# Two transformer layer stacks with attention branches, an FFN and routed experts

A Trainium2 kernel in Tile, and a series of changes to it. Each change is traced through the code, then its result is given.

The kernel runs `DEPTH` layers of `first_layer` and then `DEPTH` layers of `second_layer` over 256 tokens kept in `self.x`. Projections load weight blocks by DMA into `ring` tiles, split them into high and low F32R parts in `HL` tiles, and accumulate three matmuls per product in PSUM tiles of tag `acc`. In `experts`, tokens are routed with one-hot tiles, `expert_pass` gathers them, runs eight groups of four experts and adds the scattered result to `self.x`, while the generator `embed` places gate and embedding matmuls between the groups. Expert weights pass through a rotation of `ring`, `HL`, `hH` and `hL` tiles chosen by `weights`, and a conditional loop handles experts that receive more than `CAP` tokens. Tile derives the semaphores from the reads and writes, each pool's slots bound what is live, and `issue_after` adds further order on one engine.

## The inputs

The reference program's inputs, by name, type and shape:

~~~text
x: float32 [1, 256, 1024]
attn_norm_g: float32 [2, 1024]
w_in: float32 [2, 1024, 4768]
mla_q_norm_g: float32 [2, 256]
mla_w_uq: float32 [2, 256, 768]
mla_kv_norm_g: float32 [2, 128]
mla_w_ukv: float32 [2, 128, 1024]
mla_q_head_g: float32 [2, 96]
mla_k_head_g: float32 [2, 96]
gqa_q_head_g: float32 [2, 64]
gqa_k_head_g: float32 [2, 64]
pool_w: float32 [2, 4, 128, 128]
pool_scale: float32 [2, 512]
w_branch_mla: float32 [2, 512, 1024]
w_branch_gqa: float32 [2, 512, 1024]
w_branch_pool: float32 [2, 512, 1024]
w_out: float32 [2, 1024, 1024]
ffn_norm_g: float32 [2, 1024]
ffn_w_up: float32 [2, 1024, 5632]
ffn_conv_w: float32 [2, 3, 5632]
ffn_conv_b: float32 [2, 5632]
ffn_w_down: float32 [2, 2816, 1024]
p_2: float32 [2, 1, 256, 256]
positions_2: int32 [1, 256]
w_in_2: float32 [2, 1024, 5704]
diff_lambda_2: float32 [2, 4, 64]
diff_subln_g_2: float32 [2, 128]
w_branch_diff_2: float32 [2, 512, 1024]
w_branch_dsa_2: float32 [2, 512, 1024]
w_out_2: float32 [2, 1024, 1024]
ln1_g_2: float32 [2, 1024]
ln1_b_2: float32 [2, 1024]
w_route_group_2: float32 [2, 1024, 4]
b_route_group_2: float32 [2, 4]
w_route_expert_2: float32 [2, 1024, 32]
b_route_expert_2: float32 [2, 32]
w_exp_gate_2: float32 [2, 4, 8, 1024, 256]
w_exp_up_2: float32 [2, 4, 8, 1024, 256]
w_exp_down_2: float32 [2, 4, 8, 256, 1024]
w_ple_2: float32 [2, 256, 1024]
w_ple_gate_2: float32 [2, 1024, 1024]
ln2_g_2: float32 [2, 1024]
ln2_b_2: float32 [2, 1024]
~~~

## The kernel

This version passes the check below. Parts that the changes do not touch are left out, as marked.

~~~python
import math
from contextlib import ExitStack, nullcontext
import numpy as np
import concourse.bass as bass
import concourse.tile as tile
from concourse import mybir
F32 = mybir.dt.float32
F32R = mybir.dt.float32r
I32 = mybir.dt.int32
AF = mybir.ActivationFunctionType
ALU = mybir.AluOpType
AX = mybir.AxisListType
PSUM = bass.MemoryType.PSUM
P = 128
S = 256
D = 1024
DEPTH = 2
DFF = 2816
EPS = 1e-6
LN_EPS = 1e-5
NEG = -1e30
ALPHA = (2 * DEPTH) ** 0.25
CAP = 32
TOPK = 64
C_ID, C_CM, C_TRI, C_IOTA, C_THR = 0, 128, 512, 640, 672
C_CCM, C_SSM, C_CCG, C_SSG, C_INVF, C_EDGE, C_OWN = 680, 744, 808, 936, 1064, 1080, 1144
C_N = 1148
T_AN, T_FN, T_PS, T_CW, T_CB, T_QN, T_KVN, T_SUB, T_LG, T_LB = 0, 8, 16, 20, 152, 196, 198, 199, 200, 208
T_N = 216
R_QH, R_QHS, R_KH, R_KHS, R_GQ, R_GQS, R_GK, R_GKS, R_LAM, R_BR = 0, 96, 128, 224, 256, 320, 384, 448, 512, 768
R_N = 804
WIDE = {"w_in": (D, 4768), "mla_w_uq": (256, 768), "mla_w_ukv": (128, 1024), "w_branch_mla": (512, D),
# ... lines 33 to 35 left out
BLOCKS = {n: [(0, D, 2)] for n in ("w_out", "w_out_2", "ffn_w_down")}
# ... lines 37 to 43 left out
class Merge:
    def __init__(self, net, xf, w_gate, c0, branches, order):
        self.net, self.xf, self.wg, self.c0, self.br, self.order = net, xf, w_gate, c0, branches, order
        self.g, self.m, self.parts = {}, [None, None], None
    def gate(self, b, cb):
        def f():
            net = self.net
            g = self.g[b, cb] = net.big([P, 4, S], name="gate")
            def done(j, ps):
                net.nc.scalar.activation(g[:, 2 * j:2 * j + 2], ps, AF.Tanh, scale=0.5)
            net.proj_feat(self.xf, self.wg, 8, self.c0 + 1024 * b + 512 * cb, done)
        return f
    def add(self, b, cb):
        def f():
            net = self.net
            nc = net.nc
            w, o = self.br[b]
            first, last = b == self.order[0], b == self.order[-1]
            if first:
                self.m[cb] = net.big([P, 4, S], name="m")
            if last and self.parts is None:
                self.parts = net.new_h()
            def done(j, ps):
                g = self.g[b, cb][:, 2 * j:2 * j + 2]
# ... lines 68 to 72 left out
                nc.vector.scalar_tensor_tensor(u, g, 1.0, ps, op0=ALU.add, op1=ALU.mult)
                nc.gpsimd.tensor_add(m, m, u)
                if last:
                    hh, ll = (p[:, 4 * cb + 2 * j:4 * cb + 2 * j + 2] for p in self.parts)
                    nc.scalar.activation(hh, m, AF.Copy, scale=0.5)
                    nc.vector.scalar_tensor_tensor(ll, m, 0.5, hh.bitcast(F32), op0=ALU.mult, op1=ALU.subtract)
            net.proj_feat(lambda k: (o[0][:, k], o[1][:, k]), w, 4, 512 * cb, done)
        return f
class Net:
    def __init__(self, ctx, tc, ins, out, ring=6, hl=4, nb4=13, dbg=None):
        self.tc, self.nc, self.i, self.out, self.dbg = tc, tc.nc, ins, out, dbg or {}
        pool = lambda name, bufs, **k: ctx.enter_context(tc.tile_pool(name=name, bufs=bufs, **k))
        self.cp = pool("cp", 1)
        self.ring = pool("ring", ring)
        self.hl = pool("hl", hl)
        self.b4 = pool("b4", nb4)
        self.b2 = pool("b2", 10)
        self.xp = pool("xp", 1)
        self.tp = pool("tp", 2)
        self.acc = pool("acc", 4, space=PSUM)
        self.w = pool("w", 4, space=PSUM)
        self.n = 0
        self.nev = 0
        self.pts = {}
        self.n_ring, self.n_hl = ring, hl
        self.ahead = []
        self.todo = []
    def nm(self, s):
        self.n += 1
        return f"{s}_{self.n}"
    def big(self, shape, dt=F32, name="b"):
        return self.b4.tile(shape, dt, tag="b4", name=self.nm(name))
    def tmp(self, tag, shape, dt=F32, bufs=None):
        return self.tp.tile(shape, dt, tag=tag, name=self.nm(tag), **({"bufs": bufs} if bufs else {}))
    def small(self, shape):
        n = math.prod(shape[1:]) * 4
        assert n in (256, 512)
        return self.tmp(f"s{n}", shape, bufs={256: 7, 512: 10}[n])
    def t2(self, shape, dt=F32):
        return self.b2.tile(shape, dt, tag="b2", name=self.nm("t2"))
    def pacc(self):
        return self.acc.tile([P, 512], F32, tag="acc", name=self.nm("acc"))
    def pw(self):
        return self.w.tile([P, 512], F32, tag="w", name=self.nm("w"))
    def load_raw(self, src, shape):
        t = self.ring.tile([P, 2048], F32, tag="ring", name=self.nm("ring"))
        v = t[:, :shape[0] * shape[1]]
        self.nc.sync.dma_start(v if len(src.shape) == 2 else v.rearrange("p (a b) -> p a b", a=shape[0]), src)
        return v.rearrange("p (a b) -> p a b", a=shape[0])
    def load(self, src):
        if self.ahead:
            want, v = self.ahead.pop(0)
            assert want == src, (want, src)
            return v
        return self.load_raw(self.block(src), src[2::2])
    def block(self, src):
        (name, l), k0, nk, c0, n = src
        rows, cols = WIDE[name]
        assert (c0, n, nk) in BLOCKS[name], (name, c0, n, nk)
        at = (l * cols + c0) * rows + k0 * P * n
        ap = self.i[name]
        return bass.AP(tensor=ap.tensor, offset=ap.offset + at, ap=[[nk * n, P], [1, nk * n]])
    def load_ahead(self, srcs):
        for src in srcs:
            self.ahead.append((src, self.load_raw(self.block(src), src[2::2])))
    def new_parts(self):
        t = self.hl.tile([P, 2, 1024], F32R, tag="HL", name=self.nm("HL"))
        return t[:, 0], t[:, 1]
    def unit(self, src):
# ... lines 142 to 144 left out
        out = []
        step = -(-a // -(-a * per // 1024))
        for k in range(0, a, step):
            m = min(step, a - k)
            hv, lv = (t[:, :m * per].rearrange("p (a b) -> p a b", a=m) for t in self.new_parts())
            nc.scalar.copy(hv, v[:, k:k + m])
# ... lines 151 to 153 left out
    def mm3(self, out, a, b, start, stop):
        mm = self.nc.tensor.matmul
        mm(out, a[0], b[0], start=start, stop=False)
        mm(out, a[0], b[1], start=False, stop=False)
        mm(out, a[1], b[0], start=False, stop=stop)
    def flush(self):
        todo, self.todo = self.todo, []
        for f in todo:
            f()
    def proj_tok(self, xs, w, nk, c0, n, done):
        acc = [self.pacc() for _ in range(2)]
        step = min(4, nk)
        for k0 in range(0, nk, step):
            u = self.unit((w, k0, step, c0, n))
            for t in range(2):
                for k in range(step):
                    self.mm3(acc[t][:, :n], xs(k0 + k, t), u[k], k0 + k == 0, k0 + k == nk - 1)
        self.flush()
        for t in range(2):
            done(t, acc[t])
    def proj_feat(self, x, w, nk, c0, done):
        n = 2048 // nk
        for c in range(0, 512, n):
            u = self.unit((w, 0, nk, c0 + c, n))
            for j in range(n // 256):
                ps = self.pacc()
                self.feat_pair(ps, x, u, 256 * j)
                self.flush()
                done((c + 256 * j) // 256, ps.rearrange("p (a b) -> p a b", a=2))
    def feat_pair(self, ps, x, u, c, cut=1):
        n = S // cut
        for t in range(cut):
            for f in range(2):
                for k in range(len(u)):
                    wt = [part[:, c + f * P:c + (f + 1) * P] for part in u[k]]
                    self.mm3(ps[:, f * S + t * n:f * S + (t + 1) * n], wt, [v[:, t * n:(t + 1) * n] for v in x(k)],
                             k == 0, k == len(u) - 1)
    def proj_full(self, xs, srcs, nu, done):
        acc = [[self.pacc() for _ in range(2)] for _ in range(2)]
        for i in range(nu - 2):
            self.full_step(acc, xs, srcs, [i], nu)
        self.full_step(acc, xs, srcs, [nu - 2, nu - 1], nu)
        for t in range(2):
            for c in range(2):
                done(t, c, acc[t][c])
    def full_step(self, acc, xs, srcs, steps, nu):
        us = [self.unit(srcs(i)) for i in steps]
        for t in range(2):
            for i, u in zip(steps, us):
                for c in range(2):
                    for k in range(2):
                        wt = [part[:, c * 512:(c + 1) * 512] for part in u[k]]
                        self.mm3(acc[t][c], xs(2 * i + k, t), wt, i == 0 and k == 0, i == nu - 1 and k == 1)
# ... lines 207 to 218 left out
    def new_h(self):
        h = self.xp.tile([P, 8, S], F32R, tag="hH", name=self.nm("hH"))
        lo = self.xp.tile([P, 8, S], F32R, tag="hL", name=self.nm("hL"))
        return h, lo
# ... lines 223 to 256 left out
    def setup(self):
        nc, i = self.nc, self.i
        c = self.c = self.cp.tile([P, C_N], F32, name="const")
        self.x = self.xp.tile([P, 2, D], F32, name="x")
        self.ft = self.cp.tile([P, DEPTH, T_N], F32, name="ft")
# ... lines 262 to 268 left out
        self.ones = self.cp.tile([P, P], F32, name="ones")
        nc.gpsimd.memset(self.ones, 1.0)
        self.half = self.cp.tile([P, 8], F32, name="half")
        nc.gpsimd.memset(self.half, -0.5)
    def bcast_row(self, dst, src, start, n):
        self.nc.sync.dma_start(dst, bass.AP(tensor=src.tensor, offset=src.offset + start, ap=[[0, P], [1, n]]))
    def row_params(self, l):
        r = self.cp.tile([P, R_N], F32, tag="rows", name=self.nm("rows"))
        self.bcast_row(r, self.i["rows"], l * R_N, R_N)
        return r
# ... lines 279 to 305 left out
    def normalise(self, pr, su, causal):
        nc = self.nc
        r = self.tmp("r", [P, 2], bufs=4)
        nc.vector.reciprocal(r, su)
        for t in range(2):
            sl = (slice(0, P) if t == 0 else slice(P, P + S)) if causal else slice(t * S, t * S + S)
            nc.vector.tensor_scalar(pr[:, sl], pr[:, sl], r[:, t:t + 1], None, op0=ALU.mult)
# ... lines 313 to 328 left out
    def rsqrt(self, dst, src, eps):
        nc = self.nc
        nc.gpsimd.tensor_scalar(dst, src, eps, None, op0=ALU.add)
        nc.gpsimd.tensor_tensor(dst, dst, self.half[:, :dst.shape[-1]], op=ALU.pow)
    def evac(self, dst, src):
        self.nev += 1
        if self.nev % 2:
            self.nc.scalar.copy(dst, src)
        else:
            self.nc.vector.tensor_copy(dst, src)
# ... lines 339 to 350 left out
    def weave(*gens):
        seqs = [list(g) for g in gens]
        order = sorted(((i + 0.5) / len(s), n, i) for n, s in enumerate(seqs) for i in range(len(s)))
        for _, n, i in order:
            seqs[n][i]()
    def first_layer(self, l):
# ... lines 357 to 365 left out
        def tables(cc, ss, n, g, gs):
            t1 = self.small([P, 2, n])
            t2 = self.small([P, 2, n])
            for o, cols, r in ((t1, cc, g), (t2, ss, gs)):
                nc.gpsimd.tensor_mul(o, v3(c[:, cols:cols + 2 * n], 2), rows[:, None, r:r + n].to_broadcast([P, 2, n]))
            return t1, t2
# ... lines 372 to 380 left out
        def rope(dst, src, tab, t, nh, half, bt, add):
            t1, t2 = tab
            bc = lambda ap: ap[:, None, :].to_broadcast([P, nh, ap.shape[-1]])
            nc.vector.tensor_mul(dst, src, bc(t1[:, t]))
            nc.vector.tensor_mul(bt[:, :, :half], src[:, :, half:], bc(t2[:, t, :half]))
            nc.vector.tensor_mul(bt[:, :, half:], src[:, :, :half], bc(t2[:, t, half:]))
            add(dst, dst, bt)
# ... lines 388 to 403 left out
            def f():
                for j in range(2):
                    nc.tensor.transpose(pq[:, j * S + t * P:j * S + (t + 1) * P], cn[:, j * P:(j + 1) * P], self.ident)
                nc.tensor.transpose(pkv[:, t * P:(t + 1) * P], cn[:, 256:384], self.ident)
                if t == 1:
                    mla_parts()
# ... lines 410 to 412 left out
        def mla_parts():
            self.to_parts([cH[:, j] for j in range(2)], [cL[:, j] for j in range(2)],
                          [pq[:, j * S:(j + 1) * S] for j in range(2)], [ft[:, T_QN + j:T_QN + j + 1] for j in range(2)])
            self.to_parts(cH[:, 2], cL[:, 2], pkv[:, :S], ft[:, T_KVN:T_KVN + 1])
# ... lines 417 to 421 left out
        def sumsq(src, n, d, dst):
            sq = self.t2([P, 512])
            s3 = v3(sq[:, :n * d], n)
            nc.scalar.activation(s3, src, AF.Square)
            nc.vector.reduce_sum(dst, s3, axis=AX.X)
# ... lines 427 to 438 left out
            def f():
                tr = self.pw()
                for j in range(4):
                    nc.tensor.transpose(tr[:, j * P:(j + 1) * P], q[:, j * P:(j + 1) * P], self.ident)
                self.evac(gqT[:, :, t * P:(t + 1) * P], v3(tr, 4))
# ... lines 444 to 455 left out
            def f():
                tr = self.pw()
                nc.tensor.transpose(tr[:, :P], q.rearrange("p a b -> p (a b)"), self.ident)
                self.evac(gkT[:, t * P:(t + 1) * P], tr[:, :P])
# ... lines 460 to 467 left out
        def head_T(dst, src, t):
            def f():
                tr = self.pw()
                for j in range(4):
                    nc.tensor.transpose(tr[:96, j * P:(j + 1) * P], src[:, j], self.ident)
                self.evac(dst[:, :, t * P:(t + 1) * P], v3(tr[:96], 4))
            self.todo.append(f)
# ... lines 475 to 512 left out
        def pool_in():
            nc.gpsimd.memset(pa[:, :, 0:8], 0.0)
            nc.gpsimd.memset(pa[:, :, 264:272], 0.0)
            def done(j, ps):
                self.evac(pa[:, 2 * j:2 * j + 2, 8:264], ps)
            self.proj_feat(xf, w_in, 8, 1184, done)
# ... lines 519 to 554 left out
        def gqa_head(h):
# ... lines 556 to 564 left out
            return f
        def alloc(parts, name):
            return lambda: parts.extend(self.big([P, 4, S], F32R, name) for _ in range(2))
        mg = Merge(self, xf, w_in, 1696, [(("w_branch_mla", l), om), (("w_branch_gqa", l), og),
# ... lines 569 to 586 left out
        def done(t, cb, ps):
            xv = self.x[:, t, cb * 512:(cb + 1) * 512]
            if alpha is None:
                nc.vector.tensor_add(xv, xv, ps)
            else:
                nc.vector.scalar_tensor_tensor(xv, xv, alpha, ps, op0=ALU.mult, op1=ALU.add)
        self.proj_full(lambda k, t: (mh[:, k, t * P:(t + 1) * P], ml[:, k, t * P:(t + 1) * P]),
                       lambda u: (w, 2 * u, 2, 0, D), 4, done)
    def ffn(self, l):
# ... lines 596 to 603 left out
        def up(j):
# ... lines 605 to 626 left out
            parts[j] = a
        def down(*js):
            def xs(k, t):
                a = parts[k // 2]
                return a[:, 0, k % 2, t * P:(t + 1) * P], a[:, 1, k % 2, t * P:(t + 1) * P]
            self.full_step(acc, xs, lambda j: (w_dn, 2 * j, 2, 0, D), js, nb)
# ... lines 633 to 641 left out
    def dump(self, name, l, t):
        key = f"{name}{l}"
        if key in self.dbg:
            self.nc.sync.dma_start(self.dbg[key], t.bitcast(F32) if t.dtype == F32R else t)
    @staticmethod
    def lam_init(l):
        return 0.8 - 0.6 * math.exp(-0.3 * l)
    def rotations(self):
# ... lines 650 to 671 left out
        self.cc2 = self.cp.tile([P, 2, 16], F32, name="cc2")
        self.ss2 = self.cp.tile([P, 2, 16], F32, name="ss2")
# ... lines 674 to 676 left out
        self.gsub = self.cp.tile([P, DEPTH, 1], F32, name="gsub")
# ... lines 678 to 681 left out
    def second_layer(self, l, out=None):
# ... lines 683 to 713 left out
        def idx_a(t, ps):
            rope(iq[t][:, :5], v3(ps[:, :320], 5), t, 5)
# ... lines 716 to 766 left out
                def f():
                    tr = self.pw()
                    for j in range(4):
                        nc.tensor.transpose(tr[:, j * P:(j + 1) * P], q[:, j * P:(j + 1) * P], self.ident)
                    self.evac(dst[:, :, t * P:(t + 1) * P], v3(tr, 4))
# ... lines 772 to 774 left out
        def values(name, c0):
            dst = self.big([P, 2, 512], name=name)
            self.proj_tok(xs, w_in, 8, c0, 512, lambda t, ps: self.evac(dst[:, t], ps))
            return dst
        T = {}
# ... lines 780 to 786 left out
        ya, yb = [], []
        def alloc(parts, name):
            return lambda: parts.extend(self.big([P, 4, S], F32R, name) for _ in range(2))
        def diff_head(h):
            def f():
# ... lines 792 to 800 left out
                for t in range(2):
                    nc.vector.scalar_tensor_tensor(pr[0][:, sls[t]], pr[1][:, sls[t]], r[:, t:t + 1], pr[0][:, sls[t]],
                                                   op0=ALU.mult, op1=ALU.add)
                pt = self.probs_T(pr[0], True)
                ps = self.pw()
                vv = lambda k: T["dv"][:, k, h * P:(h + 1) * P]
                nc.tensor.matmul(ps[:, :P], pt[:, :P], vv(0), start=True, stop=True)
                nc.tensor.matmul(ps[:, P:S], pt[:, P:S], vv(0), start=True, stop=False)
                nc.tensor.matmul(ps[:, P:S], pt[:, S:S + P], vv(1), start=False, stop=True)
                ss = self.tmp("dss", [P, 2], bufs=2)
                rs = self.tmp("drs", [P, 2], bufs=2)
# ... lines 812 to 818 left out
                for t in range(2):
                    nc.vector.tensor_scalar(o[:, t * P:(t + 1) * P], ps[:, t * P:(t + 1) * P], rs[:, t:t + 1], None,
                                            op0=ALU.mult)
                tr = self.pw()
                for t in range(2):
                    nc.tensor.transpose(tr[:, t * P:(t + 1) * P], o[:, t * P:(t + 1) * P], self.ident)
                self.to_parts(ya[0][:, h], ya[1][:, h], tr[:, :S], self.gsub[:, l])
            return f
        def dsa_head(h):
            def f():
                b, j = 64 * (h % 2), h // 2
                pr, su = self.softmax_T(lambda t: T["sq"][b:b + 64, j, t * P:(t + 1) * P],
                                        lambda n: T["sk"][b:b + 64, j, :n], 0.125, mb)
                self.normalise(pr, su, True)
                self.pts[h % 2] = self.probs_T(pr, True)
                if h % 2:
                    self.pair_out(self.pts, [lambda k, n=n: T["sv"][:, k, 64 * n:64 * n + 64] for n in (h - 1, h)],
                                  True, yb[0][:, j], yb[1][:, j])
            return f
        mg = Merge(self, xf, w_in, 3656, [(("w_branch_diff_2", l), ya), (("w_branch_dsa_2", l), yb)], (0, 1))
# ... lines 839 to 846 left out
        self.early, self.slot = [], 0
        self.early = [self.weights(src) for src in [self.gate_embed(l)[:, 2 * n * D:2 * (n + 1) * D] for n in range(2)]
                      + [self.expert("gate", l, 0)]]
        self.residual(*mg.parts, w_out, ALPHA)
        self.dump("sr", l, self.x)
        nxt = [(("w_in_2", l + 1), k0, 4, c0, n) for c0, n in ((3072, 320), (3392, 264), (0, 512)) for k0 in (0, 4)][:5]
        self.experts(l, rows, lambda: self.load_ahead(nxt) if l + 1 < DEPTH else None)
        self.layer_norm(l, out)
    def norm_rows(self):
        r = self.ln_rows = self.cp.tile([8 * DEPTH, 512], F32, name="ln_rows")
        for j, n in enumerate(("ln1_g", "ln1_b", "ln2_g", "ln2_b")):
            n_rows = 2 * DEPTH
            self.nc.sync.dma_start(r[j * n_rows:(j + 1) * n_rows], self.i[f"{n}_2"].rearrange("l (a n) -> (l a) n", a=2))
    def spread(self, l, norm, which, h):
        ps = self.pw()
        r = (2 * norm + which) * 2 * DEPTH + 2 * l + h
        n = 8 * DEPTH
        self.nc.tensor.matmul(ps, self.ident[:n, r:r + 1].to_broadcast([n, P]), self.ln_rows, start=True, stop=True)
        return ps
    def moments(self, t):
        nc = self.nc
        st = self.tmp("st", [P, 2, 6], bufs=2)
        mv = self.tmp("mv", [P, 2], bufs=2)
        rs = self.tmp("lrs", [P, 1], bufs=2)
        for n in range(2):
            nc.vector.bn_stats(st[:, n], self.x[:, t, n * 512:(n + 1) * 512])
        nc.vector.bn_aggr(mv, st.rearrange("p a b -> p (a b)"))
        self.rsqrt(rs, mv[:, 1:2], LN_EPS)
        return mv[:, 0:1], rs
    def layer_norm(self, l, out=None):
        nc = self.nc
        gb = [self.spread(l, 1, r // 2, r % 2) for r in range(4)]
        for t in range(2):
            mu, rs = self.moments(t)
            for h in range(2):
                sl = slice(h * 512, (h + 1) * 512)
                x = self.x[:, t, sl]
                nc.vector.scalar_tensor_tensor(x, x, mu, gb[h], op0=ALU.subtract, op1=ALU.mult)
                nc.vector.scalar_tensor_tensor(x, x, rs, gb[2 + h], op0=ALU.mult, op1=ALU.add)
                if out is not None:
                    nc.sync.dma_start(out[0, t * P:(t + 1) * P, sl], x)
    def experts(self, l, rows, ahead):
        nc, i = self.nc, self.i
        c = self.c
        v3 = lambda ap, a: ap.rearrange("p (a b) -> p a b", a=a)
        ft = self.ft[:, l]
        gain = lambda k: (ft[:, T_LG + k:T_LG + k + 1], ft[:, T_LB + k:T_LB + k + 1])
        wr = self.t2([P, 8, 64])
        nc.sync.dma_start(wr, i["wr"][l].rearrange("(p c) f -> p c f", p=P))
        z = [self.big([P, 8, P], name="z") for _ in range(2)]
        xr = [self.big([P, 4, S], name="xr") for _ in range(2)]
        lg, pick, m8, wk = (self.small([P, 2, 64])[:, :, :40] for _ in range(4))
        nc.gpsimd.memset(lg[:, :, 32:40], NEG)
# ... lines 900 to 906 left out
        nmx = self.tmp("rnm", [P, 2, 2], bufs=1)
        mask, place, cnt, comb = (self.small([P, 2, 32]) for _ in range(4))
        oneh = [self.big([P, 32, CAP], name="oneh") for _ in range(2)]
        for t in range(2):
            mu, rs = self.moments(t)
            xv = self.x[:, t].rearrange("q (p c) -> q c p", c=8)
            for n in range(2):
                nc.vector.tensor_scalar(z[t][:, 4 * n:4 * n + 4], xv[:, 4 * n:4 * n + 4], mu, rs, op0=ALU.subtract,
                                        op1=ALU.mult)
        turned, logits = [None, None], []
        for t in range(2):
            sl = slice(t * P, (t + 1) * P)
            for j in range(2):
                ps = self.pw()
                for a in range(4):
                    turned[t] = nc.tensor.transpose(ps[:, a * P:(a + 1) * P], z[t][:, 4 * j + a], self.ident).ins
                for a in range(4):
                    self.affine(j, xr[j][:, a, sl], ps[:, a * P:(a + 1) * P], *gain(4 * j + a))
        for t in range(2):
            sl = slice(t * P, (t + 1) * P)
            ps = self.pw()
            for k in range(8):
                nc.tensor.matmul(ps[:, :64], xr[k // 4][:, k % 4, sl], wr[:, k], start=k == 0, stop=k == 7)
            logits.append(ps)
        masked = None
        for t in range(2):
            with self.tc.issue_after(masked) if t else nullcontext():
                nc.vector.tensor_add(lg[:, t, :36], logits[t][:, :36], rows[:, R_BR:R_BR + 36])
            for g in (4, 0, 1, 2, 3):
# ... lines 936 to 943 left out
            masked = nc.vector.scalar_tensor_tensor(v3(mask[:, t], 4), v3(wk[:, t, :32], 4), -2e38,
                                                    oh[:, t, :, None].to_broadcast([P, 4, 8]), op0=ALU.is_lt,
                                                    op1=ALU.mult).ins
        for t in range(2):
            masked = nc.vector.tensor_scalar(place[:, t], mask[:, t], -1e4, 1e4, op0=ALU.mult, op1=ALU.add).ins
        for t in range(2):
            ps = self.pw()
            nc.tensor.matmul(ps[:, :32], c[:, C_TRI:C_TRI + P], mask[:, t], start=True, stop=True)
            self.counted = nc.tensor.matmul(ps[:, 32:64], self.ones, mask[:, t], start=True, stop=True).ins
            if t:
                nc.vector.tensor_add(place[:, 1], place[:, 1], cnt[:, 0])
            with self.tc.issue_after(masked):
                nc.vector.tensor_add(place[:, t], place[:, t], ps[:, :32])
            nc.vector.tensor_copy(cnt[:, t], ps[:, 32:64])
            placed = self.one_hot(oneh[t], place[:, t], 0, 4)
        with self.tc.issue_after(placed):
            for t in range(2):
                placed = self.one_hot(oneh[t], place[:, t], 4, 32)
        ohb = oh[:, :, :, None].to_broadcast([P, 2, 4, 8])
        nc.vector.tensor_mul(pr4, le, ohb)
# ... lines 964 to 976 left out
        for t in range(2):
            nc.gpsimd.tensor_mul(v3(comb[:, t], 4), oh[:, t, :, None].to_broadcast([P, 4, 8]),
                                 w2[:, t, None, :].to_broadcast([P, 4, 8]))
        nc.gpsimd.tensor_add(cnt[:, 0], cnt[:, 0], cnt[:, 1])
# ... lines 981 to 986 left out
        nc.vector.tensor_copy(more, mx)
        def keep(after):
            for h in range(2):
                with self.tc.issue_after(after):
                    g1, b1 = (self.spread(l, 0, r, h) for r in range(2))
                for t in range(2):
                    x = self.x[:, t, h * 512:(h + 1) * 512]
                    zv = z[t].rearrange("q c p -> q p c")[:, 64 * h:64 * h + 64]
                    nc.vector.scalar_tensor_tensor(v3(x, 64), zv, ALPHA, v3(g1, 64), op0=ALU.mult, op1=ALU.mult)
                    nc.vector.scalar_tensor_tensor(x, b1, ALPHA, x, op0=ALU.mult, op1=ALU.add)
        self.expert_pass(l, z, oneh, comb, gain, self.weights, keep, self.embed(l, xr, turned[0]))
        ahead()
        n = nc.values_load(more[0:1, 0:1], min_val=0, max_val=7)
        with self.tc.If(n > 0):
            with self.tc.For_i(0, n, 1):
                nc.vector.tensor_scalar(place, place, -float(CAP), None, op0=ALU.add)
                again = [self.big([P, 32, CAP], name="oneh") for _ in range(2)]
                for t in range(2):
                    self.one_hot(again[t], place[:, t])
                self.expert_pass(l, z, again, comb, gain, self.spare)
    def affine(self, j, dst, src, scale, offset):
        if j % 2 == 0:
            self.nc.scalar.activation(dst, src, AF.Identity, scale=scale, bias=offset)
        else:
            self.last_affine = self.nc.vector.tensor_scalar(dst, src, scale, offset, op0=ALU.mult, op1=ALU.add).ins
    def one_hot(self, out, place, a=0, b=32):
        n = b - a
        return self.nc.vector.tensor_tensor(out[:, a:b], self.c[:, None, C_IOTA:C_IOTA + CAP].to_broadcast([P, n, CAP]),
                                            place[:, a:b, None].to_broadcast([P, n, CAP]), op=ALU.is_equal).ins
    def weights(self, src, bare=False):
        if self.early:
            return self.early.pop(0)
        n = self.slot if self.slot < 3 else (self.slot - 3) % (self.n_ring + self.n_hl + 2) + 3
        self.slot += 1
        if n < 2:
            parts = [self.big([P, D], name="we") for _ in range(2)]
        elif n == 2:
            parts = [self.t2([P, 512]) for _ in range(4)]
        elif n < 3 + self.n_ring:
            parts = [self.ring.tile([P, 2 * D], F32, tag="ring", name=self.nm("we"))]
        elif n < 3 + self.n_ring + self.n_hl:
            parts = [self.hl.tile([P, 2 * D], F32, tag="HL", name=self.nm("we"))]
        else:
            parts = [self.xp.tile([P, 2 * D], F32, tag=("hH", "hL")[n - 3 - self.n_ring - self.n_hl], name=self.nm("we"))]
        if bare:
            return parts[0], [parts[0][:, q:q + 512] for q in range(0, 2 * D, 512)]
        return self.quarters(parts, src)
    def spare(self, src, bare=False):
        return self.quarters([self.hl.tile([P, 2 * D], F32, tag="HL", name=self.nm("we"))], src)
    def quarters(self, parts, src):
        out, n = [], 2 * D // len(parts)
        for j, t in enumerate(parts):
            self.nc.sync.dma_start(t, src[:, j * n:(j + 1) * n])
            out += [t[:, q:q + 512] for q in range(0, n, 512)]
        return out
    def expert(self, w, l, e):
        return self.i[f"w_exp_{w}_2"][l, e // 8, e % 8].rearrange("(p c) f -> p (c f)", p=P)
    def gate_embed(self, l):
        return self.i["w_ple_gate_2"][l].rearrange("(p c) f -> p (c f)", p=P)
    def expert_pass(self, l, z, oneh, comb, gain, weights, keep=None, embed=None):
        nc = self.nc
        mm = nc.tensor.matmul
        flat = lambda ap: ap.rearrange("p a b -> p (a b)")
        pair_tiles = lambda: [self.big([P, 4, S], name="xg") for _ in range(2)]
        def gather(xg, pair, lo, n):
            per = 512 // n
            for j in range(8 // per):
                ps = self.pw()
                ks = range(per * j, per * j + per)
                for a, k in enumerate(ks):
                    for t in range(2):
                        mm(ps[:, a * n:(a + 1) * n], z[t][:, k], flat(oneh[t])[:, pair * S + lo:pair * S + lo + n],
                           start=t == 0, stop=t == 1)
                for a, k in enumerate(ks):
                    self.affine(j, xg[k // 4][:, k % 4, lo:lo + n], ps[:, a * n:(a + 1) * n], *gain(k))
        xg = pair_tiles()
        gather(xg, 0, 0, P)
        if embed is not None:
            next(embed)
        for g in range(8):
            ps = self.pw()
            h0 = (g % 2) * P
            for m, w in enumerate(("gate", "up")):
                wt = [weights(self.expert(w, l, 4 * g + e)) for e in range(4)]
                for k in range(8):
                    for e in range(4):
                        last = mm(ps[32 * e:32 * e + 32, m * S:(m + 1) * S],
                                  xg[k // 4][:, k % 4, h0 + 32 * e:h0 + 32 * e + 32],
                                  wt[e][k // 2][:, k % 2 * S:(k % 2 + 1) * S], start=k == 0, stop=k == 7,
                                  tile_position=(0, 32 * e)).ins
            if g == 0:
                gather(xg, 0, P, P)
            elif g % 2 and g < 7:
                xg = pair_tiles()
                gather(xg, g // 2 + 1, 0, S)
            sil = self.t2([P, S])
            hid = self.t2([P, 2, P])
            nc.scalar.activation(sil, ps[:, :S], AF.Silu)
            nc.vector.tensor_mul(hid, sil.rearrange("s (p c) -> s c p", c=2),
                                 ps[:, S:].rearrange("s (p c) -> s c p", c=2))
            if g == 0 and keep is not None:
                keep(last)
            tr = self.pw()
            for j in range(2):
                nc.tensor.transpose(tr[:, j * P:(j + 1) * P], hid[:, j], self.ident)
            for t in range(2):
                nc.tensor.transpose(tr[:, S + t * P:S + (t + 1) * P], flat(oneh[t])[:, g * P:(g + 1) * P], self.ident)
            hs = self.t2([P, 512])
            self.evac(hs, tr)
            ps = self.pw()
            for t in range(2):
                mm(ps[:, :4], flat(oneh[t])[:, g * P:(g + 1) * P], comb[:, t, 4 * g:4 * g + 4], start=t == 0, stop=t == 1)
            own = self.tmp("own", [P, 4], bufs=2)
            sw = self.tmp("sw", [P, 1], bufs=2)
            nc.vector.tensor_mul(own, ps[:, :4], self.c[:, C_OWN:C_OWN + 4])
            nc.vector.reduce_sum(sw, own, axis=AX.X)
            halves = keep is not None and g == 7
            wd = [weights(self.expert("down", l, 4 * g + e), halves) for e in range(4)]
            if halves:
                for n in range(2):
                    for e, (v, _) in enumerate(wd):
                        src = self.expert("down", l, 4 * g + e).rearrange("p (c f) -> p c f", c=2)
                        nc.sync.dma_start(v.rearrange("p (c f) -> p c f", c=2)[:, :, n * 512:(n + 1) * 512],
                                          src[:, :, n * 512:(n + 1) * 512])
                wd = [q for _, q in wd]
            y = self.big([P, D], name="y")
            def down(n):
                pd = self.pw()
                sl = slice(n * 512, (n + 1) * 512)
                for j in range(2):
                    for e in range(4):
                        mm(pd[32 * e:32 * e + 32], hs[:, j * P + 32 * e:j * P + 32 * e + 32], wd[e][2 * j + n],
                           start=j == 0, stop=j == 1, tile_position=(0, 32 * e))
                if n == 0:
                    nc.scalar.activation(y[:, sl], pd, AF.Identity, scale=sw)
                else:
                    nc.vector.tensor_scalar(y[:, sl], pd, sw, None, op0=ALU.mult)
            def scatter(t, n):
                sl = slice(n * 512, (n + 1) * 512)
                pb = self.pw()
                mm(pb, hs[:, S + t * P:S + (t + 1) * P], y[:, sl], start=True, stop=True)
                nc.vector.tensor_add(self.x[:, t, sl], self.x[:, t, sl], pb)
            down(0)
            if halves:
                for t in range(2):
                    scatter(t, 0)
                down(1)
                for t in range(2):
                    scatter(t, 1)
            else:
                down(1)
                for t in range(2):
                    for n in range(2):
                        scatter(t, n)
            if embed is not None:
                try:
                    embed.send(last)
                except StopIteration:
                    embed = None
    def embed(self, l, xr, turned):
        nc, i = self.nc, self.i
        src = self.gate_embed(l)
        acc = {(t, h): self.pacc() for t in range(2) for h in range(2)}
        def step(t, n, lhs, w, a, last, hs=(0, 1)):
            for h in hs:
                nc.tensor.matmul(acc[t, h], lhs[:, t * P:(t + 1) * P], w[2 * a + h], start=n == 0, stop=n == last)
        w = [self.weights(src[:, 2 * n * D:2 * (n + 1) * D]) for n in range(2)]
        x0 = lambda t, k, hs=(0, 1): step(t, k, xr[0][:, k], w[k // 2], k % 2, 7, hs)
        with self.tc.issue_after(turned):
            x0(0, 0)
            x0(0, 1, (0,))
        with self.tc.issue_after(self.counted):
            x0(0, 1, (1,))
        after = yield
        for t, ks in ((0, (2, 3)), (1, range(4))):
            with self.tc.issue_after(after):
                for k in ks:
                    x0(t, k)
            after = yield
        for n in range(2, 4):
            w = self.weights(src[:, 2 * n * D:2 * (n + 1) * D])
            for k in range(2 * n, 2 * n + 2):
                for t in range(2):
                    step(t, k, xr[1][:, k % 4], w, k % 2, 7)
            yield
        pT = self.t2([P, 2, S])
        nc.sync.dma_start(pT, i["pT"][l].rearrange("(p c) t -> p c t", p=P))
        tg = [self.big([P, D], name="tg") for _ in range(2)]
        sl = lambda h: slice(h * 512, (h + 1) * 512)
        for t in range(2):
            for h in range(2):
                v = tg[t][:, sl(h)]
                nc.scalar.activation(v, acc[t, h], AF.Tanh, scale=0.5)
                nc.gpsimd.tensor_scalar(v, v, 0.5, 0.5, op0=ALU.mult, op1=ALU.add)
        w = self.weights(i["w_ple_2"][l].rearrange("(p c) f -> p (c f)", p=P))
        acc = {(t, h): self.pacc() for t in range(2) for h in range(2)}
        for k in range(2):
            for t in range(2):
                step(t, k, pT[:, k], w, k, 1)
        for t in range(2):
            for h in range(2):
                v, x = tg[t][:, sl(h)], self.x[:, t, sl(h)]
                nc.vector.tensor_mul(v, v, acc[t, h])
                nc.gpsimd.tensor_add(x, x, v)
_WEIGHTS = ["x", "pool_w", "w_exp_gate_2", "w_exp_up_2", "w_exp_down_2", "w_ple_2", "w_ple_gate_2"]
_LN = ["ln1_g_2", "ln1_b_2", "ln2_g_2", "ln2_b_2"]
def _constants():
    f = np.float32
    c = np.zeros((P, C_N), f)
    p = np.arange(P)
    c[:, C_ID:C_ID + P] = np.eye(P)
    tri = np.where(p[None, :] <= p[:, None], 0.0, NEG).astype(f)
    c[:, C_CM:C_CM + P] = tri
    c[:, C_CM + 2 * P:C_CM + 3 * P] = tri
    c[:, C_TRI:C_TRI + P] = p[:, None] < p[None, :]
    c[:, C_IOTA:C_IOTA + 32] = np.arange(32)
    c[:, C_OWN:C_OWN + 4] = p[:, None] // CAP == np.arange(4)
    c[:, C_THR:C_THR + 7] = CAP * np.arange(1, 8)
    t = np.arange(S)
    for cc, cs, rot in ((C_CCM, C_SSM, 32), (C_CCG, C_SSG, 64)):
        n = rot // 4
        inv = (f(10000.0) ** (-np.arange(n, dtype=f) / f(n))).astype(f)
        ang = np.concatenate([(t // 64).astype(f)[:, None] * inv, (t % 64).astype(f)[:, None] * inv], -1)
        co, si = np.cos(ang).astype(f), np.sin(ang).astype(f)
        lay = lambda a: a.reshape(2, P, rot).transpose(1, 0, 2).reshape(P, 2 * rot)
        c[:, cc:cc + 2 * rot] = lay(np.concatenate([co, co], -1))
        c[:, cs:cs + 2 * rot] = lay(np.concatenate([-si, si], -1))
    inv = (f(1.0) / f(500000.0) ** (np.arange(0, 16, 2, dtype=f) / f(16))).astype(f)
    c[:, C_INVF:C_INVF + 16] = np.concatenate([inv, inv])
    for g, w in enumerate((2, 4, 8, 16)):
        n = np.clip(t + w - w // 2, 0, S) - np.clip(t - w // 2, 0, S)
        e = (f(w) / n.astype(f)).astype(f)
        c[:, C_EDGE + 16 * g:C_EDGE + 16 * g + 16] = np.concatenate([e[:8], e[-8:]])[None]
    return c
def _blocks(name, w):
    rows, cols = WIDE[name]
    assert w.shape == (DEPTH, rows, cols) and sum(b[1] for b in BLOCKS[name]) == cols
    out = []
    for l in range(DEPTH):
        for c0, n, nk in BLOCKS[name]:
            out.append(w[l, :, c0:c0 + n].reshape(-1, nk, P, n).transpose(0, 2, 1, 3).reshape(-1))
    return np.concatenate(out)
def _arrays(inputs):
# ... lines 1230 to 1232 left out
    L = DEPTH
# ... lines 1234 to 1244 left out
    a["wr"] = np.concatenate([g["w_route_expert_2"], g["w_route_group_2"],
                              np.zeros((L, D, 28), g["w_route_group_2"].dtype)], -1)
    a["pT"] = g["p_2"][:, 0].transpose(0, 2, 1)
    a["pos"] = g["positions_2"][0].reshape(2, P).T
    a["const"] = _constants()
    return {n: np.ascontiguousarray(v) for n, v in a.items()}
def program(tc, ins, out, dbg=None):
    with ExitStack() as ctx:
        net = Net(ctx, tc, ins, out, dbg=dbg)
        net.setup()
        for l in range(DEPTH):
            net.first_layer(l)
        net.rotations()
        net.norm_rows()
        for l in range(DEPTH):
            net.second_layer(l, out if l == DEPTH - 1 else None)
def kernel(**inputs):
    import concourse.bacc as bacc
    from concourse.bass_utils import run_bass_kernel_spmd
    nc = bacc.Bacc("TRN2", target_bir_lowering=False, num_devices=1)
    arrays = _arrays(inputs)
    ins = {n: nc.dram_tensor(f"in_{n}", a.shape, mybir.dt.from_np(a.dtype), kind="ExternalInput").ap()
           for n, a in arrays.items()}
    out = nc.dram_tensor("out_x", (1, S, D), F32, kind="ExternalOutput").ap()
    with tile.TileContext(nc) as tc:
        program(tc, ins, out)
    r = run_bass_kernel_spmd(nc, [{f"in_{n}": a for n, a in arrays.items()}], core_ids=[0])
    return r.results[0]["out_x"]
~~~

## The check

Each version is built for the chip and then run in the instruction-level simulator with its race detector on. The run must end, and the outputs must be finite and agree with the reference within bounds. A version can fail by a data race (a PSUM bank conflict among them), a semaphore race, a deadlock, NaN or inf, wrong values, a read of memory that it has not written, or a refusal by the build. The simulator fills memory that was never written with NaN and refuses most reads of bytes that still belong to an earlier tile. Tile gives a tile its slot at its first write; tiles of one tag take their slots in the order in which the code first writes them, while other ready work may be reordered; a deadlock over slots is found when the kernel is built.

## Change 1, to the kernel above

~~~diff
--- before.py
+++ after.py
@@ -79,7 +79,7 @@
             net.proj_feat(lambda k: (o[0][:, k], o[1][:, k]), w, 4, 512 * cb, done)
         return f
 class Net:
-    def __init__(self, ctx, tc, ins, out, ring=6, hl=4, nb4=13, dbg=None):
+    def __init__(self, ctx, tc, ins, out, ring=4, hl=4, nb4=16, dbg=None):
         self.tc, self.nc, self.i, self.out, self.dbg = tc, tc.nc, ins, out, dbg or {}
         pool = lambda name, bufs, **k: ctx.enter_context(tc.tile_pool(name=name, bufs=bufs, **k))
         self.cp = pool("cp", 1)
~~~

The change cuts the default number of `ring` slots from six to four and raises the number of `b4` slots from 13 to 16. Two things are to be checked: whether the pools together still fit in a partition of SBUF, and whether the five tiles that `load_ahead` requests, along with the shorter rotation in `weights`, can all get `ring` slots without a wait that cannot end.

`load_raw` asks for 2048 floats, 8 KiB per partition, so two fewer `ring` slots give back 16 KiB. The printed `big` tiles hold 1024 floats, 4 KiB. Even a slot as wide as `pa`, indexed over four rows of 272 floats, is 4352 bytes, and three of those take 12.75 KiB. No other pool grows, so the total shrinks.

`nxt` holds five blocks. Four take slots as the last expert weights are read; the fifth waits for the first to be read. `load` serves `self.ahead.pop(0)` in the same order, and `unit` copies one block at a time into `HL`, so the first copy does not need the fifth tile. The `If` body between them loads through `spare`, which uses `HL` only, and ready work may be scheduled ahead of the waiting DMA.

`self.n_ring` is 4, so `weights` cycles through ten tiles: four `ring`, four `HL`, `hH`, `hL`. At most four loads of the rotation are needed together. The `ring` tile whose slot a load wants lies ten loads back, in an earlier set whose matmuls are already traced and need nothing later. Every wait ends.

Verdict: it passes the check.

Result: the version passed the check.

## Change 2, to the kernel above

~~~diff
--- before.py
+++ after.py
@@ -1178,16 +1178,20 @@
                 v = tg[t][:, sl(h)]
                 nc.scalar.activation(v, acc[t, h], AF.Tanh, scale=0.5)
                 nc.gpsimd.tensor_scalar(v, v, 0.5, 0.5, op0=ALU.mult, op1=ALU.add)
+        yield
         w = self.weights(i["w_ple_2"][l].rearrange("(p c) f -> p (c f)", p=P))
+        after = yield
         acc = {(t, h): self.pacc() for t in range(2) for h in range(2)}
-        for k in range(2):
-            for t in range(2):
-                step(t, k, pT[:, k], w, k, 1)
+        with self.tc.issue_after(after):
+            for k in range(2):
+                for t in range(2):
+                    last = step(t, k, pT[:, k], w, k, 1)
         for t in range(2):
             for h in range(2):
                 v, x = tg[t][:, sl(h)], self.x[:, t, sl(h)]
                 nc.vector.tensor_mul(v, v, acc[t, h])
                 nc.gpsimd.tensor_add(x, x, v)
+        yield last
 _WEIGHTS = ["x", "pool_w", "w_exp_gate_2", "w_exp_up_2", "w_exp_down_2", "w_ple_2", "w_ple_gate_2"]
 _LN = ["ln1_g_2", "ln1_b_2", "ln2_g_2", "ln2_b_2"]
 def _constants():
~~~

The change adds yields to `embed`, so that loading `w_ple_2` and its matmuls fall in later groups, and places those matmuls behind the instruction received as `after`. Two things are to be checked: whether the sends in `expert_pass` carry `embed` through its last addition to `self.x` with an instruction in `after`, and whether holding `tg`, `pT` and the weights longer leaves every pool a slot to give.

`next(embed)` stops at the first yield. The sends after groups 0 to 3 run the rest of the gate matmuls, and the send after group 4 makes `pT` and `tg` and stops at the new bare `yield`. Group 5's send requests `w_ple_2` and stops at `after = yield`. Group 6's send delivers `last`, an `.ins` of that group's up matmuls, so `issue_after(after)` has an instruction, and the four additions to `self.x` follow. `step` returns nothing, so `yield last` gives `None`, which `expert_pass` discards. Group 7's send raises the caught `StopIteration`.

At group 5, `b4` holds two `z`, two `oneh`, two `tg`, four `xg` and one `y`: 11 of 13. `pT` takes one of ten `b2` slots, against three per group. The first four `acc` tiles were read by `AF.Tanh` long before.

`w_ple_2` is load 76, a `ring` tile. The six `ring` tiles are then loads 75 to 80. Loads 87 and 88, group 6's last down weights, precede its reader, but 75 (group 5 down) and 77 to 80 (group 6 gate) free slots without it. No wait closes on itself.

Verdict: it passes the check.

Result: the version passed the check.

## Change 3, on top of change 2

~~~diff
--- before.py
+++ after.py
@@ -857,8 +857,8 @@
         for j, n in enumerate(("ln1_g", "ln1_b", "ln2_g", "ln2_b")):
             n_rows = 2 * DEPTH
             self.nc.sync.dma_start(r[j * n_rows:(j + 1) * n_rows], self.i[f"{n}_2"].rearrange("l (a n) -> (l a) n", a=2))
-    def spread(self, l, norm, which, h):
-        ps = self.pw()
+    def spread(self, l, norm, which, h, ps=None):
+        ps = self.pw() if ps is None else ps
         r = (2 * norm + which) * 2 * DEPTH + 2 * l + h
         n = 8 * DEPTH
         self.nc.tensor.matmul(ps, self.ident[:n, r:r + 1].to_broadcast([n, P]), self.ln_rows, start=True, stop=True)
@@ -875,7 +875,7 @@
         return mv[:, 0:1], rs
     def layer_norm(self, l, out=None):
         nc = self.nc
-        gb = [self.spread(l, 1, r // 2, r % 2) for r in range(4)]
+        gb = self.gb
         for t in range(2):
             mu, rs = self.moments(t)
             for h in range(2):
@@ -994,7 +994,7 @@
                     zv = z[t].rearrange("q c p -> q p c")[:, 64 * h:64 * h + 64]
                     nc.vector.scalar_tensor_tensor(v3(x, 64), zv, ALPHA, v3(g1, 64), op0=ALU.mult, op1=ALU.mult)
                     nc.vector.scalar_tensor_tensor(x, b1, ALPHA, x, op0=ALU.mult, op1=ALU.add)
-        self.expert_pass(l, z, oneh, comb, gain, self.weights, keep, self.embed(l, xr, turned[0]))
+        self.expert_pass(l, z, oneh, comb, gain, self.weights, (keep, self.embed(l, xr, turned[0])))
         ahead()
         n = nc.values_load(more[0:1, 0:1], min_val=0, max_val=7)
         with self.tc.If(n > 0):
@@ -1043,11 +1043,12 @@
         return self.i[f"w_exp_{w}_2"][l, e // 8, e % 8].rearrange("(p c) f -> p (c f)", p=P)
     def gate_embed(self, l):
         return self.i["w_ple_gate_2"][l].rearrange("(p c) f -> p (c f)", p=P)
-    def expert_pass(self, l, z, oneh, comb, gain, weights, keep=None, embed=None):
+    def expert_pass(self, l, z, oneh, comb, gain, weights, main=None):
         nc = self.nc
         mm = nc.tensor.matmul
         flat = lambda ap: ap.rearrange("p a b -> p (a b)")
         pair_tiles = lambda: [self.big([P, 4, S], name="xg") for _ in range(2)]
+        keep, embed = main or (None, None)
         def gather(xg, pair, lo, n):
             per = 512 // n
             for j in range(8 // per):
@@ -1061,19 +1062,29 @@
                     self.affine(j, xg[k // 4][:, k % 4, lo:lo + n], ps[:, a * n:(a + 1) * n], *gain(k))
         xg = pair_tiles()
         gather(xg, 0, 0, P)
-        if embed is not None:
+        if main:
             next(embed)
         for g in range(8):
+            final = main and g == 7
             ps = self.pw()
             h0 = (g % 2) * P
+            last = None
             for m, w in enumerate(("gate", "up")):
+                if final and m:
+                    next(embed)
                 wt = [weights(self.expert(w, l, 4 * g + e)) for e in range(4)]
                 for k in range(8):
                     for e in range(4):
-                        last = mm(ps[32 * e:32 * e + 32, m * S:(m + 1) * S],
-                                  xg[k // 4][:, k % 4, h0 + 32 * e:h0 + 32 * e + 32],
-                                  wt[e][k // 2][:, k % 2 * S:(k % 2 + 1) * S], start=k == 0, stop=k == 7,
-                                  tile_position=(0, 32 * e)).ins
+                        if final and m and k == 0 and e == 3:
+                            last = embed.send(last)
+                        with self.tc.issue_after(last) if final and m and k == 0 and e == 3 else nullcontext():
+                            last = mm(ps[32 * e:32 * e + 32, m * S:(m + 1) * S],
+                                      xg[k // 4][:, k % 4, h0 + 32 * e:h0 + 32 * e + 32],
+                                      wt[e][k // 2][:, k % 2 * S:(k % 2 + 1) * S], start=k == 0, stop=k == 7,
+                                      tile_position=(0, 32 * e)).ins
+            if final:
+                with self.tc.issue_after(last):
+                    self.gb = [self.spread(l, 1, r // 2, r % 2, self.pacc()) for r in range(4)]
             if g == 0:
                 gather(xg, 0, P, P)
             elif g % 2 and g < 7:
@@ -1084,7 +1095,7 @@
             nc.scalar.activation(sil, ps[:, :S], AF.Silu)
             nc.vector.tensor_mul(hid, sil.rearrange("s (p c) -> s c p", c=2),
                                  ps[:, S:].rearrange("s (p c) -> s c p", c=2))
-            if g == 0 and keep is not None:
+            if main and g == 0:
                 keep(last)
             tr = self.pw()
             for j in range(2):
@@ -1100,9 +1111,8 @@
             sw = self.tmp("sw", [P, 1], bufs=2)
             nc.vector.tensor_mul(own, ps[:, :4], self.c[:, C_OWN:C_OWN + 4])
             nc.vector.reduce_sum(sw, own, axis=AX.X)
-            halves = keep is not None and g == 7
-            wd = [weights(self.expert("down", l, 4 * g + e), halves) for e in range(4)]
-            if halves:
+            wd = [weights(self.expert("down", l, 4 * g + e), final) for e in range(4)]
+            if final:
                 for n in range(2):
                     for e, (v, _) in enumerate(wd):
                         src = self.expert("down", l, 4 * g + e).rearrange("p (c f) -> p c f", c=2)
@@ -1127,7 +1137,7 @@
                 mm(pb, hs[:, S + t * P:S + (t + 1) * P], y[:, sl], start=True, stop=True)
                 nc.vector.tensor_add(self.x[:, t, sl], self.x[:, t, sl], pb)
             down(0)
-            if halves:
+            if final:
                 for t in range(2):
                     scatter(t, 0)
                 down(1)
@@ -1138,18 +1148,16 @@
                 for t in range(2):
                     for n in range(2):
                         scatter(t, n)
-            if embed is not None:
-                try:
-                    embed.send(last)
-                except StopIteration:
-                    embed = None
+            if main and g < 5:
+                embed.send(last)
     def embed(self, l, xr, turned):
         nc, i = self.nc, self.i
         src = self.gate_embed(l)
         acc = {(t, h): self.pacc() for t in range(2) for h in range(2)}
         def step(t, n, lhs, w, a, last, hs=(0, 1)):
             for h in hs:
-                nc.tensor.matmul(acc[t, h], lhs[:, t * P:(t + 1) * P], w[2 * a + h], start=n == 0, stop=n == last)
+                m = nc.tensor.matmul(acc[t, h], lhs[:, t * P:(t + 1) * P], w[2 * a + h], start=n == 0, stop=n == last)
+            return m.ins
         w = [self.weights(src[:, 2 * n * D:2 * (n + 1) * D]) for n in range(2)]
         x0 = lambda t, k, hs=(0, 1): step(t, k, xr[0][:, k], w[k // 2], k % 2, 7, hs)
         with self.tc.issue_after(turned):
~~~

The change runs the last part of `embed` inside the final group's `up` matmuls and computes `self.gb` there in `acc` tiles, which `layer_norm` reads later. Two things are to be checked: whether each `next` and `send` resumes `embed` at the intended yield and returns an instruction for `issue_after`, and whether the four `acc` slots are free for `self.gb` and keep it until `layer_norm` reads it.

Sends now follow groups 0 to 4 only, and the fifth leaves `embed` at the bare `yield`. In group 7, `next(embed)` before the up weights requests `w_ple_2` and stops at `after = yield`. The send at `k == 0 and e == 3` passes the matmul of `e == 2`. `step` now returns `m.ins`, so `yield last` hands back the final embedding matmul, and every `issue_after` here receives an instruction. The up sums are undisturbed: the Trainium skill's page "PSUM — Partial Sum Buffer" says `first_mm` clears only the bank and quadrants written, and the `acc` tiles lie in other banks than `ps`.

The first four `acc` tiles end with `AF.Tanh`, the next four with `tensor_mul(v, v, acc[t, h])`. Those reads depend on nothing in `self.gb`, so its four `pacc` tiles get the slots, and each matmul fills all 512 columns. Afterwards the loop body runs with `main` as `None` and calls no `pacc`, and `ahead()` uses `ring`. The next `pacc` is traced after `layer_norm`. `r // 2` and `r % 2` keep the order that `gb[h]` and `gb[2 + h]` read.

Verdict: it passes the check.

Result: the version passed the check.
